# A change to a kernel

A Trainium2 kernel in raw Bass. Each change is traced through the code before it is run; then its result is given, and at the end why.

## The inputs

From the reference program:

~~~python
D_MODEL = 1024
BATCH = 1
SEQ = 256
DEPTH = 2
SB_HEADS = 8
SB_HEAD_DIM = D_MODEL // SB_HEADS
SB_WIDTH = SB_HEADS * SB_HEAD_DIM
SB_BLOCK = 128
S5_WIDTH = D_MODEL // 2
S5_GROUP = 16
S5_GROUPS = S5_WIDTH // S5_GROUP
S5_STATE = 64
S5_DT_MIN = 1e-3
S5_DT_MAX = 1e-1
EVEN_IN = 4 * SB_WIDTH + 2 * S5_WIDTH
EVEN_MIX = SB_WIDTH + S5_WIDTH
GLA_HEADS = 4
GLA_KEY = D_MODEL // 2
GLA_VAL = D_MODEL
GLA_DK = GLA_KEY // GLA_HEADS
GLA_DV = GLA_VAL // GLA_HEADS
GLA_RANK = 16
GLA_TAU = 16.0
GLA_CHUNK = 64
ODD_IN = 2 * GLA_KEY + 2 * GLA_VAL + GLA_RANK
N_EVEN = (DEPTH + 1) // 2
N_ODD = DEPTH // 2
EPS = 1e-6
ATT_PATTERNS = ((128, 1), (512, 4), (2048, 16))
N_ATT_GROUPS = 3
ATT_HEADS_PER_GROUP = 4
ATT_HEAD_DIM = 128
ATT_QKV = N_ATT_GROUPS * ATT_HEADS_PER_GROUP * ATT_HEAD_DIM
ATT_OUT = ATT_HEADS_PER_GROUP * ATT_HEAD_DIM
ATT_BLOCK = 128
RET_HEADS = 4
RET_QK_DIM = D_MODEL // RET_HEADS
RET_V_DIM = D_MODEL // RET_HEADS
RET_QK = RET_HEADS * RET_QK_DIM
def setup_inputs(seed=0):
    out = dict(first_inputs(seed))
    for name, value in second_inputs(seed + 1).items():
        if name != "x":
            out[name + "_2"] = value
    return out
def setup_inputs(seed=0):
    import zlib
    import numpy as np
    out = dict(_drawn_inputs(seed))
    spreads = {}
    factors = {'even_norm_g': 3.888,
     'sb_q_norm_g': 8.0,
     'sb_k_norm_g': 8.0,
     's5_lambda_re': 64.0,
     's5_lambda_im': 38.144,
     's5_log_dt': 39.336,
     's5_b_re': 54.432,
     's5_b_im': 55.984,
     's5_c_re': 54.288,
     's5_c_im': 53.336,
     's5_b_glu': 8.0,
     'odd_norm_g': 2.777,
     'gla_b_gate': 2.793,
     'gla_o_norm_g': 5.865,
     'norm_w_2': 8.0,
     'b_ada_2': 8.0,
     'ret_gn_w_2': 8.0,
     'final_norm_w_2': 32.703}
    for name, (base, spread) in spreads.items():
        noise = np.random.default_rng([zlib.crc32(name.encode()), seed]).standard_normal(out[name].shape)
        drawn = base * np.exp(spread * noise) if base else spread * noise
        out[name] = __import__('jax').numpy.asarray(drawn.astype(out[name].dtype))
    for name, factor in factors.items():
        out[name] = (out[name] * factor).astype(out[name].dtype)
    return out
~~~

## The kernel

This version passes the check below. Parts that the changes do not touch are left out, as marked.

~~~python
import math
from contextlib import ExitStack
import numpy as np
import concourse.bass as bass
from concourse import mybir
F32 = mybir.dt.float32
F32R = mybir.dt.float32r
I32 = mybir.dt.int32
ALU = mybir.AluOpType
ACT = mybir.ActivationFunctionType
AX = mybir.AxisListType.X
P = 128
KP = 2
NRAW, NHL = 5, 3
AHEAD = 2
# ... lines 16 to 38 left out
    def of(self, *key):
        return self.sem, self.value[key]
class Engine:
    def __init__(self, eng, sem):
        self.eng, self.sem, self.count, self.prev, self.seen = eng, sem, 0, None, {}
    def wait_ge(self, sem, value):
        if self.seen.get(sem.name, 0) < value:
            self.seen[sem.name] = value
            self.eng.wait_ge(sem, value)
    def tick(self):
        self.count += 1
        self.prev = (self.sem, self.count)
        return self.sem, 1
    def mark(self, events, *key):
        events.count += 1
        assert events.value[key] == events.count, (events.sem.name, key, events.value[key], events.count)
        self.prev = (events.sem, events.count)
        return events.sem, 1
L0_ORDER = [("u", 4096), ("q0", 0), ("k0", 1024), ("v0", 2048), ("q1", 512), ("k1", 1536), ("v1", 2560),
            ("za0", 3072), ("za1", 3584), ("zb", 4608)]
L1_ORDER = [("zr", 2752, 336), ("gv0", 1024, 512), ("gv1", 1536, 512), ("gk", 512, 512), ("gq", 0, 512),
            ("z0", 2048, 352), ("z1", 2400, 352)]
GLA_K = (6, 0, 2, 4)
H_ORDER = ([("va", i, 3072 + 512 * i) for i in range(3)]
           + [("qa", i, 512 * i) for i in range(3)] + [("ka", i, 1536 + 512 * i) for i in range(3)]
           + [("zr", i, 8192 + 512 * i) for i in range(2)] + [("za", 0, 4608)]
# ... lines 65 to 73 stand in the diff
                50: ("k1", 0), 51: ("k1", 1), 54: ("q1", 0), 55: ("q1", 1)}
AT_SB_SCORES = {33 + 24 * b + h: (b, h) for b in range(2) for h in range(4)}
AT_SB_LN = (37, 60)
AT_SB_SUMS = {47 + 22 * b + h: (b, h) for b in range(2) for h in range(4)}
# ... lines 78 to 88 stand in the diff
AT_ATT = {"scores": (73, 79, 85, 91), "exp": (75, 81, 87, 93), "turn": (77, 83, 89, 95), "values": (78, 84, 90, 96),
          "gated": 112, "out": (115, 116)}
AT_RET = {"scores": (144, 147, 150, 153), "values": (146, 149, 152, 155), "rstd": 158, "gated": (161, 165),
          "turn": {167: (0, 2), 168: (4, 6)}}
AT_ANGLE = {"steps": (9, 11, 13, 15, 17), "sin": 21, "cos": 23}
AT_MRG = (186, 187, 202, 203)
AT_DOT1 = tuple(27 + 5 * i for i in range(16))
AT_ADA = [tuple(25 + 5 * i for i in range(16)), tuple(26 + 3 * i for i in range(16))]
# ... lines 97 to 101 left out
def program(nc, t, out):
    ctx = ExitStack()
    with ctx:
# ... lines 105 to 108 left out
        def events(name, keys):
            return Events(sem(name), keys)
        X = sb("X", [P, 2, 1024])
        HTh, HTl = sb("HTh", [P, 8, 256], F32R), sb("HTl", [P, 8, 256], F32R)
        with nc.sbuf_tensor("YF", [P, 2, 3072], F32) as YF:
            YFh, YFl = YF[:, 0, :], YF[:, 1, :]
# ... lines 115 to 123 left out
        with nc.sbuf_tensor("AR", [P, ARW], F32) as AR:
# ... lines 125 to 148 left out
        def const(name):
            o, w = CONST[name]
            return t["consts"][:, o:o + w]
        def flat(x):
            return x.rearrange("p a b -> p (a b)")
# ... lines 154 to 156 left out
        co, at = {}, 0
# ... lines 158 to 162 left out
        QT, KT = A0.take(8, 256), A0.take(8, 256)
# ... lines 164 to 166 left out
        UT = A0.take(4, 256)
# ... lines 168 to 174 left out
        U4 = A0.take(16, 64)
# ... lines 176 to 178 left out
        SA, SB_ = SASB[:, 0:512], SASB[:, 512:1024]
        SH = SASB.rearrange("p (s r j c) -> p s r j c", s=2, r=2, j=4)
        H = [x[:, 0:2048].rearrange("p (i m) -> p i m", i=16) for x in (YFh, YFl)]
# ... lines 182 to 188 stand in the diff
        V = YFh[:, 0:2048].rearrange("p (r n) -> p r n", r=2)
        SA2, SB2 = YFh[:, 2048:2560], YFh[:, 2560:3072]
        S2 = YFl[:, 2048:3072]
        GY = flat(M3[:, 0, :, :])[:, 0:1024].rearrange("p (k n) -> p k n", k=4)
        PW = CS[:, 1, 0:224].rearrange("p (m a b) -> p m a b", m=7, a=2)
        YB = [flat(QT[:, 4 * b:4 * b + 4, :]).rearrange("p (t n) -> p t n", t=2) for b in range(2)]
        dt, th, er, sn, cn, tmp, q1, q2 = (cols(16) for _ in range(8))
        LP = cols(128).rearrange("p (r d i) -> p r d i", r=2, d=4)
# ... lines 197 to 199 left out
        gqs, go, cact = cols(1), cols(2), cols(8)
# ... lines 201 to 208 left out
        GM, WGT = A1.take(512), A1.take(512)
# ... lines 210 to 215 left out
        RES = A1.take(4, 256)
# ... lines 217 to 243 left out
        pieces, groups, turn = [], {}, [0]
# ... lines 245 to 256 left out
        def yt(k):
# ... lines 258 to 304 left out
        NP = len(pieces)
# ... lines 306 to 325 left out
        def read(n):
            return STREAM.of("piece", n)
# ... lines 328 to 331 left out
        STAND = {1: [(4352, 5376), (6400, 7424)] + [(11776 + 2048 * i, 12800 + 2048 * i) for i in range(3)] + [(9728, 10752)],
                 2: [(13568, 23424), (14592, 15616), (16640, 17664)] + [(7424 + 2048 * i, 8448 + 2048 * i) for i in range(3)]}
        held = {groups["close", l]["at"] + 1 + i: at for l in STAND for i, at in enumerate(STAND[l])}
        ring = [n for n in range(NP) if n not in held]
        slot = {n: i % NHL for i, n in enumerate(ring)}
        before = {n: ring[i - NHL] for i, n in enumerate(ring) if i >= NHL}
# ... lines 338 to 344 left out
        made = {2 * n - 1: [n + AHEAD] for n in range(1, NP - AHEAD)}
# ... lines 346 to 354 left out
        (l_cols, l_ci, l_cr, l_pos, l_br, l_tri, l_sbm, l_gm, l_res, l_wg, l_atm, l_dec, l_g0, l_g1,
         l_fw, l_cb, l_u4) = (sem(n) for n in ("l_cols l_ci l_cr l_pos l_br l_tri l_sbm l_gm l_res l_wg l_atm l_dec "
# ... lines 357 to 361 left out
        sp = Engine(nc.sync, pe.sem)
        side_done = sem("side_done")
        done, bank_of = {}, {}
        def side(*name):
            return side_done, done[name]
# ... lines 367 to 403 left out
        SB_W = events("sb_w", [(b, h) for b in L2 for h in H4])
        SB_EXP = events("sb_exp", [(b, i) for b in L2 for i in L2])
# ... lines 406 to 413 stand in the diff
        S5_NEAR = events("s5_near", ["k"])
        S5_M2 = events("s5_m2", [(q, r) for q in H4 for r in L2])
# ... lines 416 to 419 left out
        GELU_A = events("gelu_a", [("sq", 0), ("sq", 1), ("th", 0), ("th", 1), ("hi", 0), ("hi", 1)])
        GELU_V = events("gelu_v", [("u", 0), ("u", 1), ("y", 0), ("y", 1), ("lo", 0), ("lo", 1)])
# ... lines 422 to 457 left out
        def tensor_program():
            free = {}
            held = set()
# ... lines 461 to 917 left out
        def scalar_program():
            def copy(out_, ps, **kw):
                return nc.scalar.activation(out_, ps, ACT.Copy, **kw)
            def hi(n):
                raw, wh, _ = w_in(n)
                act.wait_ge(*raw_landed(n))
                if n in before:
                    act.wait_ge(*read(before[n]))
                copy(wh, raw).then_inc(*act.mark(HI, n))
# ... lines 927 to 939 left out
            def turned(l, ti, r):
                ps = bank_of["nt", l, ti, r // 2]
                rows = slice(128 * ti, 128 * ti + 128)
# ... lines 943 to 1011 left out
            def bank_out(dst, ps, name, ti, **kw):
                act.wait_ge(*tile(name, ti))
                copy(dst, ps, **kw).then_inc(*act.mark(GA, *((name if isinstance(name, tuple) else (name,)) + (ti,))))
# ... lines 1015 to 1075 left out
            def s5_block(what):
                for r in range(2):
                    for g in range(2):
                        pr, k = slice(64 * g, 64 * g + 64), slice(16 * g, 16 * g + 16)
                        h = H[r][pr, :, :].rearrange("p i (b k) -> p b i k", b=4)
                        if what == "b0":
                            act.wait_ge(l_br, 16)
                            act.wait_ge(*S5_P.of("zero"))
                            ins = copy(h[:, 0, :, k], BR[pr, r, :, :])
                        elif what == "cp":
# ... lines 1086 to 1092 stand in the diff
                            else:
                                act.wait_ge(*S5_V.of("zero"))
                                o = M3[pr, r, :, :].rearrange("p i (t k) -> p t i k", t=4)
                                dense = (OA_ if what == "re" else OC_)[pr, :]
                                ins = copy(o[:, :, :, k], dense.rearrange("p (t i k) -> p t i k", t=4, i=16))
                ins.then_inc(*act.mark(S5_BLOCK, what))
            def s5_near(part):
                act.wait_ge(*side("near"))
                act.wait_ge(*S5_P.of("near"))
# ... lines 1102 to 1108 left out
            def s5_turned(q):
                act.wait_ge(*S5_BLOCK.of("im"))
                for r in range(2):
                    act.wait_ge(*side("m2", q, r))
                    copy(flat(M2[q][:, r, :, :]), bank_of["m2", q, r][:, :]).then_inc(*act.mark(S5_M2, q, r))
# ... lines 1114 to 1120 left out
            def gelu(time):
                y = flat(UT)
                for i in range(2):
# ... lines 1124 to 1131 left out
                    if time == AT_GELU["hi"]:
                        act.wait_ge(*GELU_V.of("y", i))
                        copy(YTh[:, 8 + 2 * i:10 + 2 * i, :], UT[:, 2 * i:2 * i + 2, :]).then_inc(
                            *act.mark(GELU_A, "hi", i))
            def gla_log(step):
# ... lines 1137 to 1143 left out
                elif step == 1:
                    act.wait_ge(*GLA_LA.of(1))
                    nc.scalar.activation(flat(EG), flat(LA), ACT.Abs).then_inc(*act.tick())
                    nc.scalar.preload_act_table_set("natural_log_exp_and_others")
                elif step == 2:
                    act.wait_ge(*act.prev)
                    nc.scalar.activation(flat(EG), flat(EG), ACT.Exp, scale=-1.0).then_inc(*act.tick())
                else:
                    act.wait_ge(*act.prev)
                    nc.scalar.activation(flat(EG), flat(EG), ACT.Ln, bias=1.0).then_inc(*act.mark(GLA_LA, "ln"))
            def gla_decays():
                act.wait_ge(*GLA_SC.of("g"))
                nc.scalar.activation(flat(EG), flat(EI), ACT.Exp, scale=1 / 16).then_inc(*act.mark(GLA_E, 1))
                act.wait_ge(*GLA_SC.of("d"))
                nc.scalar.activation(flat(ED), flat(ED), ACT.Exp, scale=1 / 16).then_inc(*act.mark(GLA_E, 2))
                nc.scalar.activation(flat(EI), flat(EI), ACT.Exp, scale=-1 / 16).then_inc(*act.mark(GLA_E, 3))
            def gla_values(ti, h2):
                act.wait_ge(*side("go", ti, h2))
# ... lines 1162 to 1229 left out
            hi(0)
            act.wait_ge(l_cols, 16)
            for q in range(2):
# ... lines 1233 to 1235 left out
                hi(1 + q)
            nc.scalar.activation(dt, co["log_dt"], ACT.Exp).then_inc(*act.mark(S5_A, "dt"))
# ... lines 1238 to 1243 stand in the diff
                    act.wait_ge(*S5_V.of("angle"))
                    nc.scalar.activation(tmp, th, ACT.Sin, scale=0.5).then_inc(*act.mark(S5_A, "half"))
                    nc.scalar.activation(sn, th, ACT.Sin).then_inc(*act.mark(S5_A, "sin"))
                if time in AT_SB_EXP:
                    b, i = AT_SB_EXP[time]
                    act.wait_ge(*SB_W.of(b, 2 * i + 1))
                    z = flat(Z)[:, 768 * i:768 * i + 768]
# ... lines 1251 to 1279 left out
                if time in AT_S5["turn"]:
                    s5_turned(AT_S5["turn"].index(time))
                if time in AT_S5["out"]:
                    s5_y(AT_S5["out"].index(time))
                if time in AT_GELU.values():
                    gelu(time)
                if time in AT_GLU_OUT:
                    i = AT_GLU_OUT.index(time)
                    act.wait_ge(*GLU_V.of(i))
# ... lines 1289 to 1298 stand in the diff
                    square(0, 1, 0)
                    square(0, 1, 1)
# ... lines 1301 to 1305 left out
                if time == AT_GLA["decay"]:
# ... lines 1307 to 1312 left out
                    gla_values(*divmod(AT_GLA["values"].index(time - 1), 2))
                if time in AT_GLA["turn"]:
# ... lines 1315 to 1325 stand in the diff
                act.wait_ge(*GNH_V.of(l))
                for step in range(210):
# ... lines 1328 to 1330 left out
                    if l == 0 and step == AT_ANGLE["sin"]:
                        act.wait_ge(*ROT_V.of("angle"))
# ... lines 1333 to 1359 left out
                    for n in made.get(time, ()):
                        if n in held and step > 10:
# ... lines 1362 to 1364 left out
                            act.wait_ge(*side("yt", "att", l, 2))
# ... lines 1366 to 1380 left out
        def vector_program():
            vt, ts, stt = nc.vector.tensor_tensor, nc.vector.tensor_scalar, nc.vector.scalar_tensor_tensor
            def lo(n):
                raw, wh, wl = w_in(n)
                dve.wait_ge(*HI.of(n))
                vt(wl, raw, wh.bitcast(F32), ALU.subtract).then_inc(*dve.mark(LO, n))
            def yt_lo(c, *name):
                dve.wait_ge(*YT_HI.of(*name))
                vt(YTl[:, c:c + 2, :], pair(bank_of[("yt",) + name]), YTh[:, c:c + 2, :].bitcast(F32),
                   ALU.subtract).then_inc(*dve.mark(YT_LO, *name))
# ... lines 1391 to 1413 left out
            def rstd(l, ti):
                both = isinstance(ti, slice)
                k = ti if both else slice(ti, ti + 1)
                y = NR[l][:, k]
                h, z, e = (x[:, k] for x in (rs_h, rs_z, rs_e))
                inv = 1.0 / 1024
                if l == 0:
                    dve.wait_ge(*SUMSQ.of(0, ti))
                    ts(h, NSS[0][:, k], -0.5 * inv, -0.5 * EPS, ALU.mult, ALU.add).then_inc(*dve.tick())
                elif both:
                    dve.wait_ge(*SUMSQ.of(l, 1, 1))
                    vt(e, NSS[l][:, 0:2], NSS[l][:, 2:4], ALU.add).then_inc(*dve.tick())
                    dve.wait_ge(*dve.prev)
                    ts(h, e, -0.5 * inv, -0.5 * EPS, ALU.mult, ALU.add).then_inc(*dve.tick())
                else:
                    dve.wait_ge(*SUMSQ.of(l, ti, 0))
                    ts(e, NSS[l][:, k], -0.5 * inv, -0.5 * EPS, ALU.mult, ALU.add).then_inc(*dve.tick())
                    dve.wait_ge(*dve.prev)
                    dve.wait_ge(*SUMSQ.of(l, ti, 1))
                    ts(h, NSS[l][:, 2 + ti:3 + ti], -0.5 * inv, e, ALU.mult, ALU.add).then_inc(*dve.tick())
                dve.wait_ge(*dve.prev)
                ts(y.bitcast(I32), h.bitcast(I32), -0.5, MAGIC_H, ALU.mult, ALU.add).then_inc(*dve.tick())
                for step in range(3):
                    dve.wait_ge(*dve.prev)
                    if both:
                        vt(z, y, y, ALU.mult).then_inc(*dve.tick())
                        dve.wait_ge(*dve.prev)
                        vt(z, z, h, ALU.mult).then_inc(*dve.tick())
                    else:
                        stt(z, y, h, y, ALU.mult, ALU.mult).then_inc(*dve.tick())
                    dve.wait_ge(*dve.prev)
                    stt(y, z, 1.5, y, ALU.add, ALU.mult).then_inc(
                        *(dve.tick() if step < 2 else dve.mark(RSTD, l, 1 if both else ti)))
            def rows(l):
                dve.wait_ge(*RSTD.of(l, 1))
                if l == 1:
                    vt(R2, NR[1], NR[1], ALU.mult)
                ts(HR[l], NR[l], 0.5, None, ALU.mult).then_inc(*dve.mark(ROWS, l))
# ... lines 1452 to 1463 left out
            def turned(l, ti, r):
                rows = slice(128 * ti, 128 * ti + 128)
# ... lines 1466 to 1521 left out
            def sincos(x, tmp, angle, part=None):
# ... lines 1523 to 1532 left out
                if part in (None, 2):
                    dve.wait_ge(*turns[0])
                    ts(x, x, 3.1415925, -3.1415925, ALU.min, ALU.max).then_inc(*dve.mark(angle, "angle"))
# ... lines 1536 to 1554 left out
            def head_norm(b):
# ... lines 1556 to 1559 left out
                for ti in range(2):
                    tk = TK[:, 0, ti, :].rearrange("p (h d) -> p h d", h=4)
                    vt(tk, tk, r[:, 4 * ti:4 * ti + 4].unsqueeze(2).to_broadcast([P, 4, 128]), ALU.mult).then_inc(
                        *dve.mark(HEAD_N, f"q{b}", ti))
            def evac0(name):
                for ti in range(2):
# ... lines 1566 to 1570 left out
                    elif name == "glu":
# ... lines 1572 to 1575 left out
                        stt(g, g, 0.25, flat(UT[:, 2 * ti:2 * ti + 2, :]), ALU.mult, ALU.mult).then_inc(
                            *dve.mark(GLU_V, ti))
            def s5_powers():
                re, im = LP[:, 0, :, :], LP[:, 1, :, :]
                dve.wait_ge(*S5_V.of("sincos"))
                dve.wait_ge(*S5_A.of("sin"))
                dve.wait_ge(*S5_A.of("er"))
                vt(re[:, 0, :], er, cn, ALU.mult).then_inc(*dve.tick())
                vt(im[:, 0, :], er, sn, ALU.mult).then_inc(*dve.tick())
                vt(m1, er, er, ALU.mult).then_inc(*dve.tick())
                dve.wait_ge(*dve.prev)
                vt(er4, m1, m1, ALU.mult).then_inc(*dve.tick())
                vt(cr, re[:, 0, :], re[:, 0, :], ALU.mult).then_inc(*dve.tick())
                vt(ci, im[:, 0, :], im[:, 0, :], ALU.mult).then_inc(*dve.tick())
                stt(im[:, 1, :], re[:, 0, :], 2.0, im[:, 0, :], ALU.mult, ALU.mult).then_inc(*dve.tick())
                dve.wait_ge(dve.sem, dve.count - 1)
                vt(re[:, 1, :], cr, ci, ALU.subtract).then_inc(*dve.tick())
# ... lines 1593 to 1595 left out
                vt(t[0], re[:, 0:2, :], r2, ALU.mult).then_inc(*dve.tick())
                vt(t[1], im[:, 0:2, :], i2, ALU.mult).then_inc(*dve.tick())
                vt(t[2], re[:, 0:2, :], i2, ALU.mult).then_inc(*dve.tick())
                vt(t[3], im[:, 0:2, :], r2, ALU.mult).then_inc(*dve.tick())
                dve.wait_ge(*dve.prev)
                vt(re[:, 2:4, :], t[0], t[1], ALU.subtract).then_inc(*dve.tick())
                vt(im[:, 2:4, :], t[2], t[3], ALU.add).then_inc(*dve.mark(S5_V, "lp"))
            def s5_factor():
                lr, li, ni = co["lam_re"], co["lam_im"], LP[:, 1, 0, :]
                dve.wait_ge(*S5_V.of("lp"))
                ts(nr, LP[:, 0, 0, :], -1.0, None, ALU.add).then_inc(*dve.tick())
# ... lines 1607 to 1621 left out
                vt(ci, ci, m1, ALU.subtract).then_inc(*dve.tick())
# ... lines 1623 to 1626 left out
            def s5_c():
# ... lines 1628 to 1636 left out
                vt(CD[:, 0], t1, t2, ALU.subtract).then_inc(*dve.tick())
                stt(CD[:, 1], t3, -1.0, t4, ALU.mult, ALU.subtract).then_inc(*dve.mark(S5_V, "cd"))
            def s5_states_in(part):
                def product(o, r, p):
                    b = BR[:, r].unsqueeze(1).to_broadcast([P, 3, 16, 16])
                    l = LP[:, p, 0:3, :].unsqueeze(3).to_broadcast([P, 3, 16, 16])
                    vt(o.rearrange("p (d i k) -> p d i k", d=3, i=16), b, l, ALU.mult).then_inc(*dve.tick())
                if part == "re":
                    dve.wait_ge(l_br, 16)
                    dve.wait_ge(*S5_V.of("lp"))
                    product(HA, 0, 0)
                    product(HB, 1, 1)
                    dve.wait_ge(*dve.prev)
                    vt(HA, HA, HB, ALU.subtract).then_inc(*dve.mark(S5_V, "hre"))
                else:
                    dve.wait_ge(*S5_V.of("hre"))
                    product(HB, 0, 1)
# ... lines 1654 to 1676 stand in the diff
                c0, s0 = TC[:, :, 0:m], TS[:, :, 0:m]
                x1, x2, y1, y2 = (flat(SZA)[:, 512 * k:512 * k + 16 * m].rearrange("p (a b) -> p a b", a=16)
                                  for k in range(4))
                if v == 0:
                    dve.wait_ge(*S5_BLOCK.of("hre"))
                    dve.wait_ge(*S5_V.of("him"))
                    dve.wait_ge(*S5_P.of("zero"))
# ... lines 1684 to 1693 left out
                vt(TC[:, :, m:2 * m], x1, x2, ALU.subtract).then_inc(*dve.mark(S5_TV, "c", v))
                dve.wait_ge(*sine)
                vt(TS[:, :, m:2 * m], y1, y2, ALU.add).then_inc(*dve.mark(S5_TV, "y", v))
            def s5_in(q):
                dve.wait_ge(*side("s5in", q))
                dve.wait_ge(*S5_TV.of("y", 5))
                dve.wait_ge(*S5_BLOCK.of("him"))
# ... lines 1701 to 1710 left out
                vt(V[:, 1, c], SA[:, 256:512], SB_[:, 0:256], ALU.subtract).then_inc(*dve.mark(S5_IN, "c2", q))
            def s5_scan(r):
                dve.wait_ge(*S5_IN.of("c2", 3))
                dve.wait_ge(*S5_P.of("decay"))
                nc.vector.tensor_tensor_scan(V[:, r, :], flat(DECAY), V[:, r, :], 0.0, ALU.mult, ALU.add).then_inc(
                    *dve.mark(S5_G, r))
            def gelu(time):
                y = flat(UT)
                for i in range(2):
# ... lines 1720 to 1730 left out
                    if time == AT_GELU["lo"]:
                        k = slice(8 + 2 * i, 10 + 2 * i)
                        dve.wait_ge(*GELU_A.of("hi", i))
                        vt(YTl[:, k, :], UT[:, 2 * i:2 * i + 2, :], YTh[:, k, :].bitcast(F32), ALU.subtract).then_inc(
# ... lines 1735 to 1744 left out
            def sb_softplus(b):
                for i in range(2):
                    c = slice(768 * i, 768 * i + 768)
                    dve.wait_ge(*SB_LN.of(b, i))
                    stt(flat(S4)[:, c], flat(Z)[:, c], 0.0, flat(S4)[:, c], ALU.max, ALU.add).then_inc(
                        *dve.mark(SB_SP, b, i))
            def sb_weights(b, h):
                dve.wait_ge(*side("sbw", b, h))
                vt(Z[:, h, :], bank_of["sbw", b, h][:, 0:384], Z[:, h, :], ALU.subtract).then_inc(*dve.mark(SB_W, b, h))
# ... lines 1754 to 1794 left out
            def gla_softplus():
                dve.wait_ge(*GLA_LA.of("ln"))
                stt(flat(LA), flat(LA), 0.0, flat(EG), ALU.min, ALU.subtract).then_inc(*dve.mark(GLA_SC, "la"))
            def gla_scan():
                dve.wait_ge(l_res, 16)
# ... lines 1800 to 1825 left out
            def gla_gate(h):
                dve.wait_ge(*GLA_R_DONE[0])
                dve.wait_ge(*SILU.of({3: "zr", 0: "z0", 1: "z1", 2: "z1"}[h], 1))
# ... lines 1829 to 1833 left out
            def rotate(name, ti):
# ... lines 1835 to 1839 left out
                dve.wait_ge(*ROT_V.of("cos"))
# ... lines 1841 to 1910 left out
            def ret_gate(l, ti):
# ... lines 1912 to 1917 left out
                dve.wait_ge(*SILU2.of("zr", l, 1, ti))
# ... lines 1919 to 1936 left out
            nc.vector.memset(M3[:, :, :, :].rearrange("p a b c -> p (a b c)"), 0.0).then_inc(*dve.mark(S5_V, "zero"))
# ... lines 1938 to 1941 left out
            for q in range(2):
# ... lines 1943 to 1945 left out
                lo(1 + q)
            ts(gqs, co["sb_q_g"], 128.0 ** -0.5, None, ALU.mult).then_inc(*dve.mark(GQS, "q"))
            ts(gbh, co["s5_bg"], 0.5, None, ALU.mult).then_inc(*dve.mark(GB_V, "b"))
            dve.wait_ge(*S5_A.of("dt"))
            vt(th, co["lam_im"], dt, ALU.mult).then_inc(*dve.tick())
# ... lines 1951 to 1956 stand in the diff
                    dve.wait_ge(*angle)
                    sincos(th, tmp, S5_V)
                if time == AT_S5["cos"]:
                    cos_of(cn, tmp, S5_A, S5_V, "sincos")
                if time == AT_S5["lp"]:
                    s5_powers()
                if time == AT_S5["factor"]:
                    s5_factor()
                if time == AT_S5["c"]:
                    s5_c()
# ... lines 1967 to 1974 stand in the diff
                    s5_table(AT_S5["table"][time])
                if time in AT_S5["in"]:
                    s5_in(AT_S5["in"].index(time))
                if time in AT_S5["scan"]:
                    s5_scan(AT_S5["scan"].index(time))
# ... lines 1980 to 1998 left out
                for b, c in AT_SB_TURN.get(time, ()):
                    yt_lo(4 * b + c, "sb", b, c)
                if time in AT_GLU_OUT:
                    i = AT_GLU_OUT.index(time)
                    k = slice(8 + 2 * i, 10 + 2 * i)
                    dve.wait_ge(*YT_HI.of("glu", 2 * i))
                    vt(YTl[:, k, :], GY[:, 2 * i:2 * i + 2, :], YTh[:, k, :].bitcast(F32), ALU.subtract).then_inc(
# ... lines 2006 to 2016 stand in the diff
                    gla_softplus()
                if time == AT_GLA["scan"]:
                    gla_scan()
                if time in AT_DOT0:
                    dot(0, AT_DOT0.index(time))
# ... lines 2022 to 2025 left out
                if time == AT_GLA["rstd"]:
# ... lines 2027 to 2029 left out
                    vt(gr.rearrange("p (t h) -> p t h", t=2), gr.rearrange("p (t h) -> p t h", t=2),
                       NR[1].unsqueeze(2).to_broadcast([P, 2, 4]), ALU.mult).then_inc(*dve.tick())
                    GLA_R_DONE[0] = dve.prev
                for h in AT_GLA["gated"].get(time, ()):
                    gla_gate(h)
# ... lines 2035 to 2045 stand in the diff
                for step in range(210):
                    time = 2 * H0[l] + step
# ... lines 2048 to 2051 left out
                    if l == 0 and step == AT_ANGLE["cos"]:
                        cos_of(CS[:, 0, :], OR[:, 0, 256:512], ROT_A, ROT_V, "cos")
# ... lines 2054 to 2109 left out
        def pool_program():
            gtt, gts = nc.gpsimd.tensor_tensor, nc.gpsimd.tensor_scalar
            def own():
                if pool.prev:
                    pool.wait_ge(*pool.prev)
            def s5_powers():
                c, s = cn, sn
                pool.wait_ge(*S5_V.of("sincos"))
                pool.wait_ge(*S5_A.of("sin"))
                for v in range(7):
                    c2, s2 = PW[:, v, 0, :], PW[:, v, 1, :]
                    own()
                    gtt(q1, c, c, ALU.mult).then_inc(*pool.tick())
                    own()
                    gtt(q2, s, s, ALU.mult).then_inc(*pool.tick())
                    own()
                    gtt(c2, q1, q2, ALU.subtract).then_inc(*pool.tick())
                    own()
                    gtt(q1, c, s, ALU.mult).then_inc(*pool.tick())
                    own()
                    gtt(s2, q1, q1, ALU.add).then_inc(*pool.mark(S5_PW, v))
                    c, s = c2, s2
            def s5_tables():
                pool.wait_ge(l_cols, 16)
                pool.wait_ge(l_ci, 16)
                own()
                gtt(DD, IDENT[0:32, 0:32].unsqueeze(1).to_broadcast([32, 16, 32]),
                    co["s5_dk"][0:32, :].unsqueeze(2).to_broadcast([32, 16, 32]), ALU.mult).then_inc(
                    *pool.mark(S5_P, "dd"))
                own()
                pool.wait_ge(*S5_V.of("lp"))
                gts(DECAY[:, :, :], er4.unsqueeze(2).to_broadcast([P, 16, 64]), 1.0, 0.0, ALU.mult, ALU.add).then_inc(
# ... lines 2142 to 2147 stand in the diff
                    own()
                    nc.gpsimd.memset(SASB.rearrange("p (a c) -> p a c", c=64)[:, :, 0:1], 0.0).then_inc(
                        *pool.mark(S5_P, "sh"))
                g = V[:, :, 256 * q:256 * q + 256]
                tc, tsn = (flat(x[:, 4 * q:4 * q + 4, :]).unsqueeze(1).to_broadcast([P, 2, 256]) for x in (TC, TS))
                own()
                gtt(SA2.rearrange("p (r n) -> p r n", r=2), g, tc, ALU.mult).then_inc(*pool.tick())
                own()
                gtt(SB2.rearrange("p (r n) -> p r n", r=2), g, tsn, ALU.mult).then_inc(*pool.tick())
# ... lines 2157 to 2161 left out
                gtt(o[:, 0], a[:, 0], b[:, 1], ALU.subtract).then_inc(*pool.tick())
                own()
                gtt(o[:, 1], a[:, 1], b[:, 0], ALU.add).then_inc(*pool.mark(S5_H, q))
# ... lines 2165 to 2174 left out
            def ada(l, i):
# ... lines 2176 to 2184 left out
                else:
                    gts(w, w, cact[:, k:k + 1], 0.0, ALU.mult, ALU.add).then_inc(*pool.tick())
                    own()
                    gtt(acc, acc, w, ALU.add).then_inc(*pool.mark(ADA_P, l, i))
            def rotate(name, ti):
# ... lines 2190 to 2196 left out
                gtt(o[:, 0, :], a[:, 0, :], b[:, 1, :], ALU.subtract).then_inc(*pool.tick())
                own()
                gtt(o[:, 1, :], a[:, 1, :], b[:, 0, :], ALU.add).then_inc(*pool.mark(ROT, kind, l, i, ti))
# ... lines 2200 to 2207 left out
            nc.gpsimd.memset(TS[:, :, 0:1], 0.0).then_inc(*pool.mark(S5_P, "zero"))
            nc.gpsimd.memset(flat(NEAR), 0.0).then_inc(*pool.mark(S5_P, "near"))
            nc.gpsimd.dma_start(CR, t["s5_c"]).then_inc(l_cr, 16)
            nc.gpsimd.dma_start(CS[:, 0, :].bitcast(I32), t["pos"].partition_broadcast(P)).then_inc(l_pos, 16)
            nc.gpsimd.dma_start(TRI, const("tri")).then_inc(l_tri, 16)
            nc.gpsimd.dma_start(SBM, const("sbmask")).then_inc(l_sbm, 16)
            for time in range(2 * groups["zr"]["at"] - 6):
# ... lines 2215 to 2228 stand in the diff
                    nc.gpsimd.memset(ST[:, :, :].rearrange("p a b -> p (a b)"), 0.0).then_inc(*pool.mark(GLA_S0, "st"))
            pool.wait_ge(*side("yt", "gla", 2))
            ada_load(0, 0)
            for l in range(2):
                for ti in range(2):
                    if l:
# ... lines 2235 to 2237 left out
                        gtt(x, x, T12[:, ti, :], ALU.add).then_inc(*pool.mark(RES_P, 1 + l, ti))
                for step in range(210):
# ... lines 2240 to 2243 left out
                    if l and step == 80:
                        pool.wait_ge(*ADA_P.of(1, 15))
                        nc.gpsimd.dma_start(FW, t["final_norm_w_2"].rearrange("(a n) -> a n", a=1).partition_broadcast(
                            P)).then_inc(l_fw, 16)
                    if step in AT_ADA[l]:
                        i = AT_ADA[l].index(step)
                        pool.wait_ge(*read(time // 2 - 1))
# ... lines 2251 to 2256 left out
            for ti in range(2):
# ... lines 2258 to 2260 left out
                gtt(x, x, T12[:, ti, :], ALU.add).then_inc(*pool.mark(RES_P, 3, ti))
        def sync_program():
            def load(n):
                p = pieces[n]
                if n >= NRAW:
                    sp.wait_ge(*LO.of(n - NRAW))
                nc.sync.dma_start(w_in(n)[0].rearrange("p (c n) -> p c n", c=KP), p["src"]).then_inc(s_raw[n % NRAW], 16)
            def dot_load(l, i):
                if i >= 2:
                    sp.wait_ge(*DOT.of(l, i - 2))
                elif l:
                    sp.wait_ge(*HT_LO.of(2, 1, 3))
                    sp.wait_ge(*ROT_A.of("sin"))
                    sp.wait_ge(*ROT_V.of("cos"))
                elif i:
# ... lines 2276 to 2287 stand in the diff
            load(0)
            sp.wait_ge(l_x[0], 16)
            for n in range(1, NRAW):
                load(n)
# ... lines 2292 to 2299 stand in the diff
                    if at_ == AT_DOT0[0] - 1:
                        dot_load(0, 1)
                    if at_ in AT_DOT0 and AT_DOT0.index(at_) < 14:
                        dot_load(0, AT_DOT0.index(at_) + 2)
                    step = at_ - 2 * H0[0]
                    if step == AT_LATE:
                        sp.wait_ge(*side("yt", "gla", 2))
                        nc.sync.dma_start(ATM, const("attmask").rearrange("p (a b) -> p a b", a=2)).then_inc(l_atm, 16)
                        nc.sync.dma_start(DEC, const("decay").rearrange("p (a b) -> p a b", a=4)).then_inc(l_dec, 16)
                        for gate, l_g, l in ((GATE0, l_g0, 0), (GATE1, l_g1, 1)):
                            nc.sync.dma_start(gate, t["b_ada_2"][l, 2048:3072].rearrange(
                                "(a n) -> a n", a=1).partition_broadcast(P)).then_inc(l_g, 16)
# ... lines 2312 to 2317 left out
            for n in range(2):
                sp.wait_ge(*FIN_A.of(0, n))
                nc.sync.dma_start(out[0, 0:128, 512 * n:512 * n + 512], XF[:, 0, 512 * n:512 * n + 512]).then_inc(
                    s_out[n], 16)
            sp.wait_ge(*FIN_V.of(1, 0))
            nc.sync.dma_start(out[0, 128:256, 0:512], XF[:, 1, 0:512]).then_inc(s_out[2], 16)
            for s in s_out:
                sp.wait_ge(s, 16)
# ... lines 2326 to 2341 left out
def constants():
# ... lines 2343 to 2350 left out
    c["glamask"] = np.tile((p <= f) & (p // 64 == f // 64), (1, 4))
# ... lines 2352 to 2389 left out
    for name, re, im, turned in (("s5_b", "s5_b_re", "s5_b_im", False), ("s5_c", "s5_c_re", "s5_c_im", True)):
        w = np.zeros((128, 2, 16, 16), np.float32)
        for r, part in enumerate((re, im)):
# ... lines 2393 to 2414 left out
~~~

## The check

Each version is built for the chip and then run in the instruction-level simulator with its race detector on. The run must end, and the outputs must be finite and agree with the reference within bounds. A version can fail by a data race, a semaphore race, a deadlock, NaN or inf, wrong values, a read of memory that it has not written, or a refusal by the build. The simulator fills memory that was never written with NaN and refuses most reads of bytes that still belong to an earlier tile.

## Change 1, to the kernel above

~~~diff
--- before.py
+++ after.py
@@ -65,9 +65,9 @@
            + [("vr", i, 7168 + 512 * i) for i in range(2)]
            + [("qr", 0, 5120), ("kr", 0, 6144), ("qr", 1, 5632), ("kr", 1, 6656)])
 TURNED = ("u", "zb", "glu", "gk", "gq", "qa", "ka", "qr", "kr")
-AT_S5 = {"powers": 1, "cos": 3, "lp": 4, "factor": 7, "c": 9, "in_re": 12, "in_im": 15, "out_re": 18, "out_im": 21,
+AT_S5 = {"powers": 1, "cos": 3, "lp": 4, "factor": 8, "c": 10, "in_re": 12, "in_im": 16, "out_re": 20,
          "heads": (24, 49), "table": {23: 0, 26: 1, 27: 2, 28: 3, 29: 4, 30: 5},
-         "block": {2: "b0", 18: "cp", 19: "hre", 22: "him", 25: "re", 28: "im"}, "near": (27, 28, 29, 30),
+         "block": {2: "b0", 18: "cp", 19: "hre", 22: "him", 25: "re", 33: "im"}, "near": (27, 28, 29, 30),
          "near_out": (32, 34), "turn": (35, 37, 38, 39), "in": (40, 42, 45, 47), "scan": (52, 54),
          "back": (55, 58, 61, 64), "out": (61, 64, 67, 70)}
 AT_HEAD_TURN = {26: ("k0", 0), 27: ("k0", 1), 29: ("q0", 0), 30: ("q0", 1),
@@ -78,11 +78,11 @@
 AT_SB_EXP = {51 + 22 * b + i: (b, i) for b in range(2) for i in range(2)}
 AT_SB_VALUES = (56, 76)
 AT_SB_GATE = (64, 77)
-AT_SB_TURN = {70: ((0, 0),), 71: ((0, 2),), 81: ((1, 0),), 82: ((1, 2),)}
+AT_SB_TURN = {70: ((0, 0),), 74: ((0, 2),), 81: ((1, 0),), 82: ((1, 2),)}
 AT_GELU = {"square": 72, "cube": 73, "tanh": 75, "y": 76, "hi": 80, "lo": 81}
 AT_GLU = 84
 AT_GLU_OUT = (89, 90)
-AT_DOT0 = (82, 86, 90, 94, 98, 112, 116, 120) + tuple(130 + 4 * i for i in range(8))
+AT_DOT0 = (82, 86, 90, 94, 98, 114, 117, 120) + tuple(130 + 4 * i for i in range(8))
 AT_GLA = {"rank": 117, "gate": 118, "ln": 121, "scan": 123, "decay": 126,
           "keys": (142, 143), "states": (145, 146, 147), "scores": (148, 149), "values": (150, 151, 152, 153),
           "rstd": 154, "gated": {154: (3,), 157: (0,), 164: (1, 2)}, "turn": {160: 3, 162: 0, 167: 1, 169: 2}}
@@ -182,7 +182,7 @@
         QT1, KT1 = flat(QT[:, 4:8, :]), flat(KT[:, 4:8, :])
         M2 = [x.rearrange("p (r j m) -> p r j m", r=2, j=4) for x in (flat(SZB), flat(VB1), KT1, YFl[:, 0:1024])]
         BR, CR = (flat(QT[:, 2 * k:2 * k + 2, :]).rearrange("p (r i k) -> p r i k", r=2, i=16) for k in range(2))
-        CD = flat(KT[:, 0:2, :]).rearrange("p (r i k) -> p r i k", r=2, i=16)
+        CD = YFh[:, 2048:2560].rearrange("p (r i k) -> p r i k", r=2, i=16)
         CP = YFl[:, 2048:3072].rearrange("p (r i k) -> p r i k", r=2, i=16)
         HA, HB, HD = flat(SZA)[:, 0:768], flat(SZA)[:, 768:1536], SASB[:, 0:768]
         OA_, OB_, OC_ = QT1, KT1, flat(VB1)
@@ -406,8 +406,8 @@
         SB_O = events("sb_o", [(b, ti) for b in L2 for ti in L2])
         SB_G = events("sb_g", [(b, ti) for b in L2 for ti in L2])
         S5_A = events("s5_a", ["dt", "er", "half", "sin"])
-        S5_V = events("s5_v", ["zero", "er", "angle", "sincos", "lp", "cd", "hre", "him", "re", "im"])
-        S5_P = events("s5_p", ["zero", "near", "dd", "decay", "sh"])
+        S5_V = events("s5_v", ["zero", "er", "angle", "sincos", "lp", "cd", "hre", "him", "re"])
+        S5_P = events("s5_p", ["zero", "near", "dd", "decay", "im", "sh"])
         S5_PW = events("s5_pw", range(7))
         S5_TV = events("s5_tv", [(x, v) for v in range(6) for x in "cy"])
         S5_BLOCK = events("s5_block", ["b0", "cp", "hre", "him", "re", "im"])
@@ -1086,7 +1086,7 @@
                             act.wait_ge(*S5_V.of("cd"))
                             ins = copy(CP[pr, r, :, k], CD[pr, r, :, :])
                         elif r == (what in ("im", "him")):
-                            act.wait_ge(*S5_V.of(what))
+                            act.wait_ge(*(S5_P if what == "im" else S5_V).of(what))
                             if what in ("hre", "him"):
                                 dense = (HA if what == "hre" else HD)[pr, :]
                                 ins = copy(h[:, 1:4, :, k], dense.rearrange("p (b i k) -> p b i k", b=3, i=16))
@@ -1238,6 +1238,8 @@
             act.wait_ge(*S5_V.of("er"))
             nc.scalar.activation(er, er, ACT.Exp).then_inc(*act.mark(S5_A, "er"))
             for time in range(2 * groups["zr"]["at"] - 6):
+                for n in made.get(time, ()):
+                    hi(n)
                 if time in ENDS:
                     evac0(ENDS[time])
                 if time == 1:
@@ -1289,10 +1291,11 @@
                     act.wait_ge(*tile("glu", 1))
                     copy(YTh[:, 8 + 2 * i:10 + 2 * i, :], GY[:, 2 * i:2 * i + 2, :]).then_inc(
                         *act.mark(YT_HI, "glu", 2 * i))
-                for n in made.get(time, ()):
-                    hi(n)
             next_layer(1)
             for time in range(2 * groups["zr"]["at"], 2 * H0[0] - 6):
+                if not any(n in held for n in made.get(time, ())):
+                    for n in made.get(time, ()):
+                        hi(n)
                 if time in ENDS:
                     evac1(ENDS[time])
                 if time == 2 * groups["zr"]["at"] + 2:
@@ -1315,11 +1318,11 @@
                     h = AT_GLA["turn"][time]
                     act.wait_ge(*GO.of("g"))
                     yt_hi_scaled(YTh, 2 * h, lambda j: go[:, j:j + 1], "gla", h)
-                for n in made.get(time, ()):
-                    if n in held:
-                        act.wait_ge(*side("go", 1, 1))
-                        act.wait_ge(*side("yt", "gla", 2))
-                    hi(n)
+                if any(n in held for n in made.get(time, ())):
+                    act.wait_ge(*side("go", 1, 1))
+                    act.wait_ge(*side("yt", "gla", 2))
+                    for n in made[time]:
+                        hi(n)
             act.wait_ge(*side("yt", "gla", 2))
             for l in range(2):
                 next_layer(2 + l)
@@ -1654,23 +1657,16 @@
                     product(HD, 1, 0)
                     dve.wait_ge(*dve.prev)
                     vt(HD, HD, HB, ALU.add).then_inc(*dve.mark(S5_V, "him"))
-            def s5_states_out(part):
+            def s5_states_out():
                 def product(o, r, p):
                     c = CD[:, r].unsqueeze(1).to_broadcast([P, 4, 16, 16])
                     l = LP[:, p, :, :].unsqueeze(3).to_broadcast([P, 4, 16, 16])
                     vt(o.rearrange("p (t i k) -> p t i k", t=4, i=16), c, l, ALU.mult).then_inc(*dve.tick())
-                if part == "re":
-                    dve.wait_ge(*S5_V.of("cd"))
-                    product(OA_, 0, 0)
-                    product(OB_, 1, 1)
-                    dve.wait_ge(*dve.prev)
-                    vt(OA_, OA_, OB_, ALU.add).then_inc(*dve.mark(S5_V, "re"))
-                else:
-                    dve.wait_ge(*S5_V.of("re"))
-                    product(OB_, 0, 1)
-                    product(OC_, 1, 0)
-                    dve.wait_ge(*dve.prev)
-                    vt(OC_, OC_, OB_, ALU.subtract).then_inc(*dve.mark(S5_V, "im"))
+                dve.wait_ge(*S5_V.of("cd"))
+                product(OA_, 0, 0)
+                product(OB_, 1, 1)
+                dve.wait_ge(*dve.prev)
+                vt(OA_, OA_, OB_, ALU.add).then_inc(*dve.mark(S5_V, "re"))
             def s5_table(v):
                 m = 1 << v
                 cb, sb_ = (PW[:, v + 1, k, :].unsqueeze(2).to_broadcast([P, 16, m]) for k in range(2))
@@ -1951,6 +1947,8 @@
             angle = dve.prev
             vt(er, co["lam_re"], dt, ALU.mult).then_inc(*dve.mark(S5_V, "er"))
             for time in range(2 * groups["zr"]["at"] - 6):
+                for n in made.get(time, ()):
+                    lo(n)
                 if time in ENDS:
                     evac0(ENDS[time])
                 if time == 1:
@@ -1967,8 +1965,8 @@
                 for part in ("re", "im"):
                     if time == AT_S5["in_" + part]:
                         s5_states_in(part)
-                    if time == AT_S5["out_" + part]:
-                        s5_states_out(part)
+                if time == AT_S5["out_re"]:
+                    s5_states_out()
                 if time in AT_S5["heads"]:
                     head_norm(AT_S5["heads"].index(time))
                 if time in AT_S5["table"]:
@@ -2006,11 +2004,15 @@
                         *dve.mark(YT_LO, "glu", 2 * i))
                 if time in AT_DOT0:
                     dot(0, AT_DOT0.index(time))
-                for n in made.get(time, ()):
-                    lo(n)
             next_layer(1)
             ts(go, co["gla_o_g"], 0.5, None, ALU.mult).then_inc(*dve.mark(GO, "g"))
             for time in range(2 * groups["zr"]["at"], 2 * H0[0] - 6):
+                if not any(n in held for n in made.get(time, ())):
+                    for n in made.get(time, ()):
+                        lo(n)
+                if time == 2 * groups["zr"]["at"] + 5:
+                    rstd(1, slice(0, 2))
+                    rows(1)
                 if time in ENDS:
                     evac1(ENDS[time])
                 if time == AT_GLA["ln"]:
@@ -2035,11 +2037,9 @@
                 if time in AT_GLA["turn"]:
                     h = AT_GLA["turn"][time]
                     yt_lo_scaled(YTl, YTh, 2 * h, lambda j: go[:, j:j + 1], "gla", h)
-                for n in made.get(time, ()):
-                    lo(n)
-                if time == 2 * groups["zr"]["at"] + 2:
-                    rstd(1, slice(0, 2))
-                    rows(1)
+                if any(n in held for n in made.get(time, ())):
+                    for n in made[time]:
+                        lo(n)
             for l in range(2):
                 next_layer(2 + l)
                 ts(GNH[l], co[f"gn{l}"], 0.5, None, ALU.mult).then_inc(*dve.mark(GNH_V, l))
@@ -2142,6 +2142,17 @@
                     *pool.tick())
                 own()
                 nc.gpsimd.memset(DECAY[:, :, 0:1], 0.0).then_inc(*pool.mark(S5_P, "decay"))
+            def s5_states_out():
+                def product(o, r, p):
+                    c = CD[:, r].unsqueeze(1).to_broadcast([P, 4, 16, 16])
+                    l = LP[:, p, :, :].unsqueeze(3).to_broadcast([P, 4, 16, 16])
+                    own()
+                    gtt(o.rearrange("p (t i k) -> p t i k", t=4, i=16), c, l, ALU.mult).then_inc(*pool.tick())
+                pool.wait_ge(*S5_V.of("re"))
+                product(OB_, 0, 1)
+                product(OC_, 1, 0)
+                own()
+                gtt(OC_, OC_, OB_, ALU.subtract).then_inc(*pool.mark(S5_P, "im"))
             def s5_back(q):
                 pool.wait_ge(*S5_G.of(1))
                 if q == 0:
@@ -2215,14 +2226,11 @@
                 if time == AT_S5["powers"]:
                     s5_powers()
                     s5_tables()
+                    s5_states_out()
                 if time in AT_S5["back"]:
                     s5_back(AT_S5["back"].index(time))
                 if time == 60:
                     nc.gpsimd.dma_start(CB[:, :], t["c_2"].partition_broadcast(P)).then_inc(l_cb, 16)
-            pool.wait_ge(*read(groups["zr"]["at"] + 1))
-            nc.gpsimd.dma_start(GM, const("glamask")).then_inc(l_gm, 16)
-            nc.gpsimd.dma_start(RES, const("reset")).then_inc(l_res, 16)
-            nc.gpsimd.dma_start(WGT[0:16, :], t["gla_w_gate"][0]).then_inc(l_wg, 16)
             for time in range(2 * groups["zr"]["at"], 2 * H0[0] - 6):
                 if time == AT_GLA["scores"][0]:
                     own()
@@ -2276,12 +2284,11 @@
                     sp.wait_ge(*CACT_V.of("row"))
                 nc.sync.dma_start((DOT1 if l else DOT0)[:, i % 2, :], t["w_ada_t"][l, 128 * i:128 * i + 128, :]).then_inc(
                     s_dot[i % 2], 16)
-            def u_spread():
+            def u_spread(b):
                 sp.wait_ge(*GA.of("u", 1))
-                for b in range(4):
-                    for q in range(4):
-                        nc.sync.dma_start(U4[32 * b:32 * b + 32, 4 * q:4 * q + 4, :],
-                                          UT[32 * q:32 * q + 32, :, 64 * (3 - b):64 * (3 - b) + 64]).then_inc(l_u4, 16)
+                for q in range(4):
+                    nc.sync.dma_start(U4[32 * b:32 * b + 32, 4 * q:4 * q + 4, :],
+                                      UT[32 * q:32 * q + 32, :, 64 * (3 - b):64 * (3 - b) + 64]).then_inc(l_u4, 16)
             xv = t["x"][0].rearrange("(t p) n -> p t n", p=P)
             for ti in range(2):
                 nc.sync.dma_start(X[:, ti, :], xv[:, ti, :]).then_inc(l_x[ti], 16)
@@ -2292,8 +2299,13 @@
             for n in range(NRAW, NP):
                 time = 2 * (n - NRAW) - 5
                 for at_ in (time - 1, time):
-                    if at_ == 10:
-                        u_spread()
+                    if at_ in (10, 12, 14, 16):
+                        u_spread((at_ - 10) // 2)
+                    if at_ == 2 * groups["zr"]["at"] + 4:
+                        sp.wait_ge(*read(groups["zr"]["at"] + 1))
+                        nc.sync.dma_start(WGT[0:16, :], t["gla_w_gate"][0]).then_inc(l_wg, 16)
+                        nc.sync.dma_start(RES, const("reset")).then_inc(l_res, 16)
+                        nc.sync.dma_start(GM, const("glamask")).then_inc(l_gm, 16)
                     if at_ == AT_DOT0[0] - 5:
                         sp.wait_ge(*side("sbo", 1, 1))
                         dot_load(0, 0)
~~~

### Trace

Step 1. The diff in order.
- `AT_S5`: factor 7→8, c 9→10, in_im 15→16, out_re 18→20, out_im gone, block "im" 28→33.
- `AT_SB_TURN`: (0,2) 71→74. `AT_DOT0`: 112→114, 116→117.
- `CD` moves from KT[:, 0:2] to YFh[:, 2048:2560].
- "im" leaves S5_V and enters S5_P between "decay" and "sh"; the ACT wait follows it.
- ACT and Vector: `hi(n)` and `lo(n)` move to the head of each trip, except held pieces in the second loop.
- Vector: `s5_states_out` keeps only "re"; Pool gains the "im" half (OB_, OC_).
- Vector: `rstd(1, ...)` and `rows(1)` move from +2 to +5.
- GM, RES, WGT loads move from Pool to sync; `u_spread` is cut into four calls.

Step 2. Event orders, because `mark` asserts `events.value[key] == events.count`. S5_V is marked zero, er, angle, sincos, lp, cd (10), hre (12), him (16), re (20), which matches the list. Pool marks zero and near before its loop, dd and decay in `s5_tables`, im in `s5_states_out`, and sh in `s5_back`, whose first time is 55. This matches too. S5_BLOCK runs 2, 18, 19, 22, 25, 33 in list order. The removed S5_V "im" has one printed waiter, and that line now picks S5_P.

Step 3. The new CD bytes. YFh[:, 2048:2560] is also SA2. H[0] and V end at column 2048, and CP lies in YFl, so neither overlaps. Writer: `vt(CD[:, 0], ...)` and `stt(CD[:, 1], ...)`, marked cd. Readers: ACT cp after S5_V cd; Vector re after cd; Pool im after `S5_V.of("re")`, which follows cd. Next writer: Pool `gtt(SA2..., g, tc)` behind `S5_G.of(1)` and `own()`.
Is ACT's cp read finished by then? S5_G follows S5_IN, and `s5_in` waits `S5_BLOCK.of("him")`, counted after cp on one in-order engine. Ordered. Pool's memsets on lines 2200 to 2207 are left out, as are the temporaries in `s5_c`; whether one touches these columns cannot be read.

Step 4. OB_ = KT1, OC_ = VB1. Vector's last touch of OB_ is the add that marks re, and Pool waits for it before `product(OB_, 0, 1)`. Each Pool product has `own()` in front, and so has the final subtract, so reads after writes across Q7 cores have a semaphore wait. M2[2] also occupies KT1: `s5_turned` waits `S5_BLOCK.of("im")`, which waits S5_P im, so the overwrite comes after Pool's reads. M2[1] on VB1 is written after ACT itself copied OC_, through the same wait.
Values: formerly OC_ = CD1·LP0 − CD0·LP1, and the Pool code gives the same. Operands are SBUF, f32, with three free dimensions, and there is no PSUM operand, as Pool requires.

Step 5. Can Pool's wait for re close a cycle? Pool holds PW 0..6, dd and decay finished before it. Vector reaches time 20 without im; its tables from 23 need PW and `S5_P.of("zero")`, both earlier marks. ACT at 33 waits for Pool, which needs only Vector at 20. The first s5_back is at 55. No cycle there.

Step 6. Block "im" now stands at 33, after the near parts at 27 to 30. ACT's `s5_near` waits `side("near")` at 32, now before im at 33; near likely does not depend on im. The turn copies start at 35, after 33. The tensor program's place for m2 is left out.

Step 7. `hi` at the head of a trip. made[2m−1] = [m+2], and before[m+2] = m−1 while no held piece intervenes. At time 1: hi(3) waits read(0). At 33: hi(19) waits read(16), PE times 32 and 33. At 101: hi(53) waits read(50).
The question is whether PE, at a time up to 2m−1, needs ACT or Vector work of that same trip. Times printed show gaps: re 25, im 33, turn 35, in 40; exp 51 and 52, values 56; gelu lo 81, glu 84. Evacuations consume PE results of their own time, so PE needs them only later. At 33 in particular hi(19) precedes im, and PE would hang only if it asked for im before finishing piece 16; a transposition copied at 35 need not be issued that early. No printed line shows such a cycle.

Step 8. Second loop. With 40 pieces for L0, 2 for glu and 12 for `even_w_out`, zr stands at 54, which agrees with rank at 117. Held pieces of close 1 then start at 87, made in this loop at 167, 169, 171 and 173; these stay at the tail behind `side("go", 1, 1)` and `side("yt", "gla", 2)`. hi(82) at 159 to hi(85) at 165 go to the head, so the n order of HI and LO is kept. The two `any(...)` tests exclude each other and each runs its whole list, so the regrouping skips none and runs none twice.

Step 9. `rstd(1, ...)` at 113. ACT issues its squares at +2 = 110, before; SUMSQ is waited for inside. Vector's lo(59) at 113 waits HI(59), then read(56). The zr group ends at 115, so the evacuation that scales by rows comes later. A wait on ROWS by ACT between 110 and 113 would close a cycle, but no printed line has one; lines 1301 to 1305 are left out. dot at 114 touches other data, and DOT order is kept.

Step 10. Sync. `u_spread(b)` for 10, 12, 14, 16 gives b = 0..3, 16 DMAs in all, l_u4 still 256; the first call's GA wait covers the rest. At 112 sync waits read(55), the same wait Pool had, before WGT, RES, GM.
What did Pool's own order add? PE's piece 55 comes after the close group, which consumed the glu output, hence S5_H, hence Pool's S5 work. So the old bytes are ordered transitively. Blocking on sync: read(55) needs only pieces whose raw loads were issued long before load(64). The sources and printed `A1.take` targets show no cast, which HWDGE would not do; AR is F32. Each semaphore still gets one 16.

Step 11. dot_load at 114 waits DOT(0,5), and at 117 DOT(0,6); Vector reaches both without load(65) or load(66), whose pieces are made from 125 on. SB_TURN at 74 still precedes 81, so YT_HI and YT_LO orders hold, and YB[0] is separate from YB[1].

Step 12. No fault is found in the printed lines. The riskiest access is Pool's write of OB_ and OC_ with CD in SA2's columns, closed by `pool.wait_ge(*S5_V.of("re"))` and ACT's wait on S5_P im. Remaining doubt, in rank: a deadlock from the earlier `hi` against unseen PE order, then an unseen alias of YFh 2048:2560. The forecast is a pass.

Verdict before the run: it passes the check (chance of passing: 80 in 100).

### Result

The version failed with a data race.

~~~text
RaceCondition: Single-core race (core 0)
READ(AR) without proper synchronization with prior op WRITE(AR) which is Pool instruction #78, but this READ is only synchronized with Pool instructions through #77.
Prior Instruction I-10131 :  PL Memset wait:S[s5_h]>=4 out=[dt.float32@AR_set+19968:[[25664, 128], [1, 1024]]] mode=Const constant=0  update:S[gla_s0]++1
Current Instruction I-855 :  PE Matmult out=[dt.float32@B2_set:[[512, 128], [1, 64]]] in=[dt.float32@AR_set+21248:[[25664, 128], [1, 64]], dt.float32@AR_set+19968:[[25664, 128], [1, 128]]] start_tensor_calc=False stop_tensor_calc=True tile_size=(128, 128) tile_position=(0, 0) 
~~~

## Trying a fix

Pool instruction #78 is the memset of `ST`, 1024 floats from byte 19968 of `AR`, waiting only for `s5_h` >= 4, which is `own()` on Pool's last `S5_H` mark. Matmult I-855 reads `AR` at 21248 and 19968, both inside those 4096 bytes, and is ordered only after #77: it is likely an S5 output product that waits for `S5_H` and still needs the old contents. Before the change Pool ran `pool.wait_ge(*read(groups["zr"]["at"] + 1))` ahead of its three loads, and that wait also held the later memset back. The change moved it to sync with the loads, so step 10 covered the loads but not the memset. Pool needs the wait again; directly at the memset it suffices, and the loads can stay on sync, which has its own copy.

~~~diff
--- before.py
+++ after.py
@@ -2235,4 +2235,5 @@
                 if time == AT_GLA["scores"][0]:
                     own()
+                    pool.wait_ge(*read(groups["zr"]["at"] + 1))
                     nc.gpsimd.memset(ST[:, :, :].rearrange("p a b -> p (a b)"), 0.0).then_inc(*pool.mark(GLA_S0, "st"))
             pool.wait_ge(*side("yt", "gla", 2))
~~~

The memset again follows PE's read of piece zr + 1, hence every earlier PE read of these bytes, exactly as in the passing version. Pool had this wait before, no event count changes, and piece 55 does not need `GLA_S0`, so no cycle comes in. What remains is a second fault that the race hid, in the sync loads, the earlier `hi` and `lo`, or the later `rstd`; the printed lines show none. Chance of passing: 85 in 100.

The patched version passed the check.

The pass confirms that the `ST` memset lacked the order that Pool's moved wait used to give; the patched version was not run on a chip. The patch cures the fault by restoring that order. The three loads stay on sync with their own wait, and only the memset's freedom to run right after Pool's last `S5_H` is given up. The naming of the matmul as an S5 output product rests on left-out lines, and the pass does not settle it. The try misread the message's units: an access pattern's offset counts elements, as its steps do. The memset covers elements 19968 to 20991 of each `AR` row; the operand of 128 elements at 19968 lies inside that range, and the one at 21248 lies outside it.

## Why change 1 failed

The Trainium skill's architecture overview gives the deciding rule: engines run in parallel and only semaphores order them. The `time` in Pool's loop is a build-time counter and emits no wait. Before the change the deleted `read` wait protected the memset, since matmuls finish in program order and the earlier reads were then done. A chip could be harmed too: an operand could become zero before the product (not run).

The trace in hindsight. Step 10 went wrong. It asked "What did Pool's own order add?" and answered only for the three DMAs now on sync, finding that "the old bytes are ordered transitively". It never asked which Pool instructions still stood behind the deleted wait. The diff's own context prints the next ones, `if time == AT_GLA["scores"][0]:` and `own()`, and a `memset(ST[:, :, :]...)` follows in the kernel.

Taking `own()` there and looking up `pool.prev` gives the mark of `S5_H` for q = 3: the memset is free as soon as Pool's own S5 work ends, and nothing then holds it behind reads that the PE has yet to make. The overlay of `ST` is not printed, but the deleted wait itself pointed at reuse of old bytes.

Step 12 therefore named the wrong riskiest access, the Pool products into OB_ and OC_. The deadlock that it ranked first did not appear in the failing run, nor in the patched version, which keeps the earlier `hi`.

To carry over. When loads move to another queue and their wait goes with them, follow the old engine's stream past the deleted wait and list, for each later access to shared memory, what still orders it after the other engines' accesses that the wait covered. A build-time loop counter orders nothing.
